# Rescheduling of the first norm's statistics steps within the first FFN unit's pending queue

A Trainium2 kernel in Tile, reviewed for correctness before it was run.

## The reference

~~~python
import jax, jax.numpy as jnp
from jax import lax
import numpy as np
D_MODEL = 2048
BATCH = 1
SEQ = 256
DEPTH = 1
HEAD_DIM = 64
N_Q_HEADS = (D_MODEL // 2) // HEAD_DIM
N_KV_HEADS = N_Q_HEADS // 4
GROUP = N_Q_HEADS // N_KV_HEADS
ATTN_WIDTH = N_Q_HEADS * HEAD_DIM
KV_WIDTH = N_KV_HEADS * HEAD_DIM
CONV_WIDTH = D_MODEL // 2
CONV_K = 3
WINDOW = 128
BLOCK = 128
ROPE_THETA = 500000.0
ROT_DIM = HEAD_DIM // 4
D_FF = ((8 * D_MODEL // 3 + 255) // 256) * 256
RMS_EPS = 1e-6
ATTN_SCALE = HEAD_DIM ** -0.5
NEG_INF = -1e30
IN_WIDTHS = (CONV_WIDTH, CONV_WIDTH, CONV_WIDTH, ATTN_WIDTH, KV_WIDTH, KV_WIDTH, D_MODEL, D_MODEL)
IN_SPLITS = tuple(int(s) for s in np.cumsum(IN_WIDTHS)[:-1])
IN_TOTAL = int(sum(IN_WIDTHS))
kernel_name = "hybrid_macaron_conv_swa_gated"
def rms_norm(x, g):
    xf = x.astype(jnp.float32)
    y = xf * lax.rsqrt(jnp.mean(xf * xf, axis=-1, keepdims=True) + RMS_EPS)
    return (y * g.astype(jnp.float32)).astype(x.dtype)
def swiglu(h, w_gu, w_down):
    g, u = jnp.split(h @ w_gu, 2, axis=-1)
    return (jax.nn.silu(g) * u) @ w_down
def rope_tables(seq_len):
    inv_freq = 1.0 / (ROPE_THETA ** (jnp.arange(0, ROT_DIM, 2, dtype=jnp.float32) / ROT_DIM))
    ang = jnp.arange(seq_len, dtype=jnp.float32)[:, None] * inv_freq[None, :]
    return jnp.cos(ang)[None, :, None, :], jnp.sin(ang)[None, :, None, :]
def partial_rope(x, cos, sin):
    half = ROT_DIM // 2
    xf = x.astype(jnp.float32)
    x1, x2, xp = xf[..., :half], xf[..., half:ROT_DIM], xf[..., ROT_DIM:]
    out = jnp.concatenate([x1 * cos - x2 * sin, x2 * cos + x1 * sin, xp], axis=-1)
    return out.astype(x.dtype)
def causal_short_conv(u, w):
    S = u.shape[1]
    up = jnp.pad(u, ((0, 0), (CONV_K - 1, 0), (0, 0)))
    y = up[:, 0:S] * w[0]
    for j in range(1, CONV_K):
        y = y + up[:, j:j + S] * w[j]
    return y
def banded(t, nb):
    B = t.shape[0]
    tp = jnp.pad(t, ((0, 0), (BLOCK, 0), (0, 0), (0, 0)))
    tb = tp.reshape(B, nb + 1, BLOCK, t.shape[2], t.shape[3])
    return jnp.concatenate([tb[:, :-1], tb[:, 1:]], axis=2)
def sliding_window_gqa_sinks(q, k, v, sinks):
    B, S = q.shape[0], q.shape[1]
    nb = S // BLOCK
    qb = q.reshape(B, nb, BLOCK, N_KV_HEADS, GROUP, HEAD_DIM)
    kb, vb = banded(k, nb), banded(v, nb)
    s = jnp.einsum('bnqhgd,bnkhd->bnhgqk', qb, kb).astype(jnp.float32) * ATTN_SCALE
    qi = jnp.arange(BLOCK)[:, None] + BLOCK
    ki = jnp.arange(2 * BLOCK)[None, :]
    diff = qi - ki
    in_window = (diff >= 0) & (diff < WINDOW)
    key_pos = jnp.arange(nb)[:, None] * BLOCK + jnp.arange(2 * BLOCK)[None, :] - BLOCK
    valid = in_window[None] & (key_pos >= 0)[:, None, :]
    s = jnp.where(valid[None, :, None, None], s, NEG_INF)
    sink = sinks.astype(jnp.float32).reshape(1, 1, N_KV_HEADS, GROUP, 1, 1)
    m = jnp.maximum(jnp.max(s, axis=-1, keepdims=True), sink)
    p = jnp.exp(s - m)
    denom = jnp.sum(p, axis=-1, keepdims=True) + jnp.exp(sink - m)
    o = jnp.einsum('bnhgqk,bnkhd->bnqhgd', p / denom, vb.astype(jnp.float32))
    return o.reshape(B, S, ATTN_WIDTH).astype(q.dtype)
def hybrid_mixer(h, w_in, conv_w, q_norm_g, k_norm_g, sinks, w_out_conv, w_out_attn, w_o, cos, sin):
    B, S, _ = h.shape
    xc, bg, cg, q, k, v, ga, gb = jnp.split(h @ w_in, IN_SPLITS, axis=-1)
    ya = (bg * causal_short_conv(cg * xc, conv_w)) @ w_out_conv
    q = rms_norm(q.reshape(B, S, N_Q_HEADS, HEAD_DIM), q_norm_g)
    k = rms_norm(k.reshape(B, S, N_KV_HEADS, HEAD_DIM), k_norm_g)
    v = v.reshape(B, S, N_KV_HEADS, HEAD_DIM)
    q = partial_rope(q, cos, sin)
    k = partial_rope(k, cos, sin)
    yb = sliding_window_gqa_sinks(q, k, v, sinks) @ w_out_attn
    merged = jax.nn.sigmoid(ga) * ya + jax.nn.sigmoid(gb) * yb
    return merged @ w_o
def setup_inputs(seed: int = 0) -> dict:
    key = jax.random.key(seed)
    ks = jax.random.split(key, 18)
    f32 = jnp.float32
    def w(k, shape, fan_in):
        return jax.random.normal(k, shape, f32) * (fan_in ** -0.5)
    def gain(k, n):
        return 1.0 + 0.02 * jax.random.normal(k, (DEPTH, n), f32)
    return {
        "x": jax.random.normal(ks[0], (BATCH, SEQ, D_MODEL), f32),
        "g_ffn1": gain(ks[1], D_MODEL),
        "w_gu1": w(ks[2], (DEPTH, D_MODEL, 2 * D_FF), D_MODEL),
        "w_down1": w(ks[3], (DEPTH, D_FF, D_MODEL), D_FF),
        "g_mix": gain(ks[4], D_MODEL),
        "w_in": w(ks[5], (DEPTH, D_MODEL, IN_TOTAL), D_MODEL),
        "conv_w": w(ks[6], (DEPTH, CONV_K, CONV_WIDTH), CONV_K),
        "q_norm_g": gain(ks[7], HEAD_DIM),
        "k_norm_g": gain(ks[8], HEAD_DIM),
        "sinks": 0.5 * jax.random.normal(ks[9], (DEPTH, N_Q_HEADS), f32),
        "w_out_conv": w(ks[10], (DEPTH, CONV_WIDTH, D_MODEL), CONV_WIDTH),
        "w_out_attn": w(ks[11], (DEPTH, ATTN_WIDTH, D_MODEL), ATTN_WIDTH),
        "w_o": w(ks[12], (DEPTH, D_MODEL, D_MODEL), D_MODEL),
        "g_ffn2": gain(ks[13], D_MODEL),
        "w_gu2": w(ks[14], (DEPTH, D_MODEL, 2 * D_FF), D_MODEL),
        "w_down2": w(ks[15], (DEPTH, D_FF, D_MODEL), D_FF),
    }
def reference(x, g_ffn1, w_gu1, w_down1, g_mix, w_in, conv_w, q_norm_g, k_norm_g, sinks,
              w_out_conv, w_out_attn, w_o, g_ffn2, w_gu2, w_down2):
    cos, sin = rope_tables(x.shape[1])
    for l in range(DEPTH):
        x = x + 0.5 * swiglu(rms_norm(x, g_ffn1[l]), w_gu1[l], w_down1[l])
        x = x + hybrid_mixer(rms_norm(x, g_mix[l]), w_in[l], conv_w[l], q_norm_g[l], k_norm_g[l],
                             sinks[l], w_out_conv[l], w_out_attn[l], w_o[l], cos, sin)
        x = x + 0.5 * swiglu(rms_norm(x, g_ffn2[l]), w_gu2[l], w_down2[l])
    return x
_drawn_inputs = setup_inputs
def setup_inputs(seed=0):
    import zlib
    import numpy as np
    out = dict(_drawn_inputs(seed))
    spreads = {}
    factors = {'g_ffn1': 5.321,
     'g_mix': 3.378,
     'q_norm_g': 101.589,
     'k_norm_g': 38.704,
     'sinks': 64.0,
     'g_ffn2': 23.92}
    for name, (base, spread) in spreads.items():
        noise = np.random.default_rng([zlib.crc32(name.encode()), seed]).standard_normal(out[name].shape)
        drawn = base * np.exp(spread * noise) if base else spread * noise
        out[name] = __import__('jax').numpy.asarray(drawn.astype(out[name].dtype))
    for name, factor in factors.items():
        out[name] = (out[name] * factor).astype(out[name].dtype)
    return out
~~~

## The kernel before

This version read memory that it had not written, or went out of bounds:

~~~text
RuntimeError: Attempt to read data for sbuf tensor xT_126 (id: 18) accessed memory that's uninitialized
~~~

~~~python
from contextlib import ExitStack
import numpy as np
import concourse.bacc as bacc
import concourse.bass as bass
import concourse.tile as tile
from concourse import mybir
from concourse._compat import with_exitstack
from concourse.bass_utils import run_bass_kernel_spmd
from concourse.masks import make_identity
F32 = mybir.dt.float32
F32R = mybir.dt.float32r
AF = mybir.ActivationFunctionType
ALU = mybir.AluOpType
AX = mybir.AxisListType
PSUM = bass.MemoryType.PSUM
P = 128
D = 2048
S = 256
TB = S // P
NKD = D // P
DFF = 5632
UNITS = (4, 4, 3)
PAIRS = NKD // 2
PLAN = "sppspspp"
HD = 64
NQ = 16
NKV = 4
GRP = NQ // NKV
CW = 1024
NC8 = CW // P
CK = 3
ROT = 16
THETA = 500000.0
EPS = 1e-6
NEG = -1e30
SCALE = HD ** -0.5
NCH = 512
UKT = NCH // P
ND = D // NCH
RAW = 4 * NCH
SUB = 2 * NCH
BUFS = 3
MORE = 2
WAKE = 8
REST = 7
@with_exitstack
def hybrid_layer(ctx: ExitStack, tc: tile.TileContext, a: dict, out: bass.AP):
    nc = tc.nc
    const = ctx.enter_context(tc.tile_pool(name="const", bufs=1))
    keep = ctx.enter_context(tc.tile_pool(name="keep", bufs=1))
    wraw = ctx.enter_context(tc.tile_pool(name="wraw", bufs=BUFS))
    wsplit = ctx.enter_context(tc.tile_pool(name="wsplit", bufs=BUFS))
    work = ctx.enter_context(tc.tile_pool(name="work", bufs=2))
    small = ctx.enter_context(tc.tile_pool(name="small", bufs=2))
    ps_mm = ctx.enter_context(tc.tile_pool(name="ps_mm", bufs=2, space=PSUM))
    ps_t = ctx.enter_context(tc.tile_pool(name="ps_t", bufs=2, space=PSUM))
    ps_a = ctx.enter_context(tc.tile_pool(name="ps_a", bufs=1, space=PSUM))
    gains = const.tile([P, 3, NKD], F32, name="gains")
    nc.scalar.dma_start(gains, a["gains"])
    x_res = keep.tile([P, TB, D], F32, name="x_res")
    convw = const.tile([P, NC8, CK], F32, name="convw")
    qkg = const.tile([P, 2, HD], F32, name="qkg")
    sinks = const.tile([P, NQ], F32, name="sinks")
    rope = const.tile([P, TB, 2, ROT // 2], F32, name="rope")
    warm = const.tile([P, 1], F32, name="warm")
    nc.vector.memset(warm, 0.0)
    nc.scalar.activation(warm, warm, AF.Silu)
    ident = const.tile([P, P], F32, name="ident")
    make_identity(nc, ident)
    ones = const.tile([P, P], F32, name="ones")
    nc.gpsimd.memset(ones, 1.0)
    wake = ps_t.tile([P, NCH], F32, tag="tr", name="wake")
    for _ in range(WAKE):
        nc.tensor.matmul(wake[:, :P], ones, ident, start=True, stop=True)
    mask = const.tile([P, 2 * P], F32, name="mask")
    nc.gpsimd.memset(mask, 0.0)
    nc.gpsimd.affine_select(
        out=mask[:, :P], in_=mask[:, :P], compare_op=ALU.is_gt, fill=NEG,
        base=0, pattern=[[1, P]], channel_multiplier=-1,
    )
    nc.gpsimd.affine_select(
        out=mask[:, P:], in_=mask[:, P:], compare_op=ALU.is_ge, fill=NEG,
        base=0, pattern=[[-1, P]], channel_multiplier=1,
    )
    def split(dst, src):
        nc.scalar.copy(dst[0], src)
        nc.vector.tensor_tensor(dst[1], src, dst[0].bitcast(F32), op=ALU.subtract)
    def halves(cat, k0, k1):
        return cat[:, k0:k1, 0], cat[:, k0:k1, 1]
    def transpose4(srcs, name):
        pt = ps_t.tile([P, 2, S], F32, tag="tr", name=name)
        for j in range(2):
            for t in range(TB):
                nc.tensor.transpose(
                    pt[:, j, t * P:(t + 1) * P], srcs[t][:, j * P:(j + 1) * P], ident
                )
        return pt
    pending, posts = [], []
    def run(queue, n=1):
        for _ in range(min(n, len(queue))):
            queue.pop(0)()
    class Feed:
        def __init__(self):
            self.groups, self.parts = [], []
            self.fetched = self.split = self.taken = 0
            self.raw, self.ready = {}, {}
            self.pool = None
            self.homes = []
        def add(self, dram, width, cuts=None, on_fetch=None, on_split=None, plan=None):
            for c0 in range(0, width, RAW):
                n = min(RAW, width - c0)
                g, o, ws, whole = len(self.groups), 0, [], not cuts
                if plan and plan[c0 // RAW] == "s":
                    for form in "ud":
                        self.parts.append((g, 0, SUB, c0, None, form))
                    self.parts.append((g, SUB, SUB, c0, None, "r"))
                    self.parts.append((g, 0, NCH, c0, None, "r"))
                    o = n
                while o < n:
                    w = cuts.pop(0) if cuts else min(SUB, n - o)
                    ws.append(w)
                    self.parts.append((g, o, w, c0 + o, on_split, "p" if plan else ""))
                    o += w
                self.groups.append((dram[:, c0:c0 + n], c0, [n] if whole else ws, on_fetch))
        def fetch(self, upto):
            while self.fetched < min(upto, len(self.groups)):
                g = self.fetched
                self.fetched += 1
                dram, c0, ws, hook = self.groups[g]
                raw = wraw.tile([P, RAW], F32, tag="raw", name="raw")
                o = 0
                for w in ws:
                    nc.sync.dma_start(raw[:, o:o + w], dram[:, o:o + w])
                    if hook:
                        hook(c0 + o, w)
                    o += w
                self.raw[g] = raw
        def sums(self, raw):
            b = raw.rearrange("p (b n) -> p b n", n=NCH)
            u = self.u = self.pool.tile([P, 4, NCH], F32, tag="u", name="u")
            nc.vector.tensor_tensor(u[:, :2], b[:, 0:4:3], b[:, 1:2].broadcast_to([P, 2, NCH]), op=ALU.add)
            nc.vector.tensor_tensor(u[:, 2], u[:, 0], b[:, 3], op=ALU.add)
            nc.vector.tensor_tensor(u[:, 3], u[:, 2], b[:, 2], op=ALU.add)
        def take(self):
            if self.homes and self.taken:
                self.homes.pop(0)
            while self.split < len(self.parts):
                i = self.split
                g, o, w, col, hook, form = self.parts[i]
                own = [h for h in self.homes if h is wsplit]
                if len(own) < BUFS:
                    home = wsplit
                elif form and self.pool and len(self.homes) - len(own) < MORE:
                    home = self.pool
                else:
                    break
                self.split += 1
                self.homes.append(home)
                self.fetch(g + BUFS)
                hi = home.tile([P, SUB], F32R, tag="hi", name="hi", bufs=BUFS if home is wsplit else MORE)
                lo = home.tile([P, SUB], F32R, tag="lo", name="lo", bufs=BUFS if home is wsplit else MORE)
                src = self.raw[g][:, o:o + w]
                if form == "u":
                    self.sums(self.raw[g])
                if form in ("u", "d"):
                    z = 2 * (form == "d")
                    src = self.u[:, z:z + 2].rearrange("p b n -> p (b n)")
                split((hi[:, :w], lo[:, :w]), src)
                if hook:
                    hook(col, w)
                self.ready[i] = hi, lo, w, col
            self.taken += 1
            run(posts, 1 if len(posts) < 5 else 3)
            return self.ready.pop(self.taken - 1)
    feed = Feed()
    def by_token(x, kts, name, step, apart=False, hold=posts):
        if apart:
            ps = [ps_a.tile([P, NCH], F32, tag=tag, name=name) for tag in ("sc", "po")]
        else:
            both = ps_mm.tile([P, TB, NCH], F32, tag="mm", name=name)
            ps = [both[:, t] for t in range(TB)]
        k0 = 0
        while k0 < kts:
            hi, lo, w, _ = feed.take()
            nk = w // NCH
            for t in range(TB):
                ts = slice(t * P, (t + 1) * P)
                for j in range(nk):
                    k = k0 + j
                    js = slice(j * NCH, (j + 1) * NCH)
                    nc.tensor.matmul(ps[t], x[:, k, 0, ts], hi[:, js], start=k == 0, stop=False)
                    nc.tensor.matmul(ps[t], x[:, k, 0, ts], lo[:, js], start=False, stop=False)
                    nc.tensor.matmul(ps[t], x[:, k, 1, ts], hi[:, js], start=False, stop=k == kts - 1)
            k0 += nk
            run(pending)
        hold.append(lambda: step(ps))
    def by_column(x, kts, name, *steps):
        ps = ps_mm.tile([P, 2, NCH], F32, tag="mm", name=name)
        k0 = 0
        while k0 < kts:
            hi, lo, w, _ = feed.take()
            nk = w // (2 * P)
            for k in range(k0, k0 + nk):
                for b in range(2):
                    o = (2 * (k - k0) + b) * P
                    whi, wlo = hi[:, o:o + P], lo[:, o:o + P]
                    both = x[:, k].rearrange("p h s -> p (h s)")
                    last = k == kts - 1
                    if last:
                        nc.tensor.matmul(ps[:, b, :S], wlo, x[:, k, 0], start=False, stop=False)
                    nc.tensor.matmul(ps[:, b], whi, both, start=k == 0, stop=last)
                    if not last:
                        nc.tensor.matmul(ps[:, b, :S], wlo, x[:, k, 0], start=False, stop=False)
            k0 += nk
            run(pending)
        box = []
        def fold():
            t = work.tile([P, 2, S], F32, tag="fold", name=f"{name}_t")
            nc.scalar.copy(t, ps[:, :, S:])
            s = work.tile([P, 2, S], F32, tag="sum", name=f"{name}_s", bufs=4)
            nc.vector.tensor_tensor(s, ps[:, :, :S], t, op=ALU.add)
            box.append(s)
            steps[0](s)
        posts.append(fold)
        posts.extend(lambda f=f: f(box[0]) for f in steps[1:])
    def rsqrt(v, shape, name):
        y = small.tile(shape, F32, name=f"{name}_y")
        t = small.tile(shape, F32, name=f"{name}_t")
        nc.scalar.activation(y, v, AF.Sqrt)
        nc.vector.reciprocal(y, y)
        nc.vector.tensor_tensor(t, y, y, op=ALU.mult)
        nc.vector.tensor_tensor(t, t, v, op=ALU.mult)
        nc.vector.tensor_scalar(t, t, -0.5, 1.5, op0=ALU.mult, op1=ALU.add)
        nc.vector.tensor_tensor(y, y, t, op=ALU.mult)
        return y
    class Norm:
        def __init__(self, which):
            self.which = which
            self.spread_done, self.forms, self.turned = False, {}, 0
            self.h = keep.tile([P, NKD, 2, S], F32R, tag="h", name=f"h{which}")
            self.rows = keep.tile([P, S], F32, tag="rows", name=f"rows{which}")
        def part(self, k, src):
            g = gains[:, self.which, k:k + 1]
            nc.scalar.activation(self.h[:, k, 0], src, AF.Copy, scale=g)
            nc.vector.scalar_tensor_tensor(
                self.h[:, k, 1], src, g, self.h[:, k, 0].bitcast(F32), op0=ALU.mult, op1=ALU.subtract
            )
        def scaled(self, s, engine=nc.vector):
            assert self.spread_done
            engine.tensor_tensor(
                s, s, self.rows.unsqueeze(1).broadcast_to([P, 2, S]), op=ALU.mult
            )
        def finish(self, ssq):
            v = small.tile([P, TB], F32, name="var")
            nc.vector.tensor_scalar(v, ssq, 1.0 / D, EPS, op0=ALU.mult, op1=ALU.add)
            self.rstd = rsqrt(v, [P, TB], "rs")
            self.diag = small.tile([P, TB, P], F32, name="diag", bufs=1)
            for t in range(TB):
                nc.vector.tensor_scalar(self.diag[:, t], ident, self.rstd[:, t:t + 1], None, op0=ALU.mult)
        def spread(self):
            pt = ps_t.tile([P, 2, S], F32, tag="tr", name="spread")
            for t in range(TB):
                nc.tensor.matmul(pt[:, 0, t * P:(t + 1) * P], ones, self.diag[:, t], start=True, stop=True)
            nc.scalar.copy(self.rows, pt[:, 0])
            self.spread_done = True
        def turn_into_forms(self, p, pool):
            k = 2 * p
            h = self.h[:, k:k + 2]
            t = pool.tile([P, 2, S], F32, tag="rn", name="rn")
            nc.vector.tensor_tensor(t, h[:, :, 0].bitcast(F32), h[:, :, 1].bitcast(F32), op=ALU.add)
            nc.vector.tensor_tensor(t, t, self.rows.unsqueeze(1).broadcast_to([P, 2, S]), op=ALU.mult)
            if PLAN[p] == "s":
                f = pool.tile([P, 3, P], F32, tag="rf", name="rf")
                a11, a21, a12, a22 = t[:, 0, :P], t[:, 0, P:], t[:, 1, :P], t[:, 1, P:]
                nc.vector.tensor_tensor(f[:, 0], a22, a21, op=ALU.subtract)
                nc.vector.tensor_tensor(a21, a11, a21, op=ALU.subtract)
                nc.vector.scalar_tensor_tensor(f[:, 1], a21, -1.0, a22, op0=ALU.mult, op1=ALU.subtract)
                nc.vector.tensor_tensor(f[:, 2], a12, f[:, 1], op=ALU.add)
                self.forms[p] = pool.tile([P, 2, 3, P], F32R, tag=f"forms{p}", name=f"forms{p}")
                split((self.forms[p][:, 0], self.forms[p][:, 1]), f)
            split((h[:, :, 0], h[:, :, 1]), t)
    class NormOfColumns(Norm):
        def __init__(self, which, xT, pool):
            super().__init__(which)
            self.dram = xT
            self.xT = pool.tile([P, NKD, S], F32, name="xT")
            self.pool = pool
            self.acc = pool.tile([P, 4, S], F32, name="acc")
        def fetch(self, col, w):
            ks = slice(-(-col // SUB), -(-(col + w) // SUB))
            if ks.start < ks.stop:
                nc.sync.dma_start(self.xT[:, ks], self.dram[:, ks])
        def parts(self, col, w):
            for k in range(-(-col // SUB), -(-(col + w) // SUB)):
                self.part(k, self.xT[:, k])
        def stats(self, c):
            x = self.xT[:, 4 * c:4 * c + 4]
            dst = self.pool.tile([P, 4, S], F32, tag="sq", name="sq", bufs=2) if c else self.acc
            nc.scalar.activation(dst, x, AF.Square)
            if c:
                nc.gpsimd.tensor_tensor(self.acc, self.acc, dst, op=ALU.add)
        def sums(self):
            nc.vector.tensor_tensor(self.acc[:, :2], self.acc[:, :2], self.acc[:, 2:], op=ALU.add)
            nc.vector.tensor_tensor(self.acc[:, 0], self.acc[:, 0], self.acc[:, 1], op=ALU.add)
        def total(self):
            pt = ps_t.tile([P, TB], F32, tag="tr", name="ssq")
            for t in range(TB):
                nc.tensor.matmul(
                    pt[:, t:t + 1], self.acc[:, 0, t * P:(t + 1) * P], ones[:, :1], start=True, stop=True
                )
            self.finish(pt)
    class NormOfTokens(Norm):
        def __init__(self, which):
            super().__init__(which)
            self.ssq = small.tile([P, TB, ND], F32, name="ssq")
        def stats(self, n):
            for t in range(TB):
                junk = work.tile([P, NCH], F32, tag="fold", name="junk")
                nc.scalar.activation(
                    junk, x_res[:, t, n * NCH:(n + 1) * NCH], AF.Square,
                    accum_out=self.ssq[:, t, n:n + 1],
                )
        def total(self):
            ssq = small.tile([P, TB], F32, name="ssqs")
            nc.vector.tensor_reduce(ssq, self.ssq, axis=AX.X, op=ALU.add)
            self.finish(ssq)
        def turn(self, c):
            col = c * 2 * P
            pt = transpose4([x_res[:, t, col:col + 2 * P] for t in range(TB)], "xt")
            for j in range(2):
                self.part(2 * c + j, pt[:, j])
    def add_ffn(w_gu, w_down, first=None):
        u0 = 0
        for units in UNITS:
            for u in range(u0, u0 + units):
                hooks = dict(plan=PLAN if u else None)
                if first and u == 0:
                    cuts = [NCH, NCH] + [SUB] * 7
                    hooks = dict(cuts=cuts, on_fetch=first.fetch, on_split=first.parts)
                feed.add(w_gu[u], NKD * SUB, **hooks)
            for n in range(ND):
                feed.add(w_down[n, :, u0 * UKT * NCH:(u0 + units) * UKT * NCH], units * UKT * NCH)
            u0 += units
    def add_mixer():
        for n in range(3):
            feed.add(a["w_qkv"][n], NKD * NCH)
        for n in range(NC8 + NC8 // 2):
            feed.add(a["w_mix"][n], NKD * 2 * P)
        for c in range(NKD // 2):
            for b, w in enumerate((a["w_oc"], a["w_oa"])):
                feed.add(a["w_mix"][NC8 + NC8 // 2 + 2 * c + b], NKD * 2 * P)
                feed.add(w[c], NC8 * 2 * P)
        for n in range(ND):
            feed.add(a["w_o"][n], NKD * NCH)
    class Unit:
        def __init__(self, norm, fpool, late_pool):
            self.norm, self.fpool, self.pool = norm, fpool, late_pool
            self.begun = set()
            self.banks = {}
        def bank(self, name):
            if name in ("a0", "a1", "b0", "b1"):
                if name[0] not in self.banks:
                    self.banks[name[0]] = ps_mm.tile([P, 2, NCH], F32, tag="mm", name="gu")
                return self.banks[name[0]][:, int(name[1])]
            if name not in self.banks:
                pool, tag = dict(p1=(ps_t, "tr"), p6=(ps_t, "tr"), p5=(ps_a, "sc"), p7=(ps_a, "po"))[name]
                self.banks[name] = pool.tile([P, NCH], F32, tag=tag, name=name)
            return self.banks[name]
        def product(self, name, x, hi, lo, last):
            ps = self.bank(name)
            nc.tensor.matmul(ps, x[0], hi, start=name not in self.begun, stop=False)
            nc.tensor.matmul(ps, x[0], lo, start=False, stop=False)
            nc.tensor.matmul(ps, x[1], hi, start=False, stop=last)
            self.begun.add(name)
        def act_part(self, k, t):
            return [self.norm.h[:, k, z, t * P:(t + 1) * P] for z in range(2)]
        def plain(self, hi, lo, w, col, last):
            for c in range(0, w, NCH):
                k, z = divmod((col + c) // NCH, 2)
                for t in range(TB):
                    self.product("ab"[t] + str(z), self.act_part(k, t), hi[:, c:c + NCH], lo[:, c:c + NCH], last)
        def seven(self, p, last):
            f = self.norm.forms[p]
            x = {"p5": [f[:, z, 0] for z in range(2)], "p6": [f[:, z, 1] for z in range(2)],
                 "a1": [f[:, z, 2] for z in range(2)], "p7": self.act_part(2 * p, 1),
                 "b0": self.act_part(2 * p + 1, 1), "a0": self.act_part(2 * p + 1, 0),
                 "p1": self.act_part(2 * p, 0)}
            for names in (("p5", "p7"), ("p6", "b0"), ("a0", "a1"), ("p1",)):
                hi, lo, _, _ = feed.take()
                for j, name in enumerate(names):
                    js = slice(j * NCH, (j + 1) * NCH)
                    self.product(name, x[name], hi[:, js], lo[:, js], last and name[0] == "p")
                run(pending)
        def gather(self):
            self.g = self.fpool.tile([P, TB, NCH], F32, tag="g", name="g", bufs=2)
            self.v = self.pool.tile([P, TB, NCH], F32, tag="v", name="v")
            g, v, b = self.g, self.v, self.banks
            nc.scalar.copy(g[:, 0], b["p1"])
            nc.vector.tensor_tensor(g[:, 1], g[:, 0], b["p6"], op=ALU.add)
            nc.vector.tensor_tensor(v[:, 0], g[:, 1], b["p5"], op=ALU.add)
            nc.vector.tensor_tensor(g[:, 1], g[:, 1], b["p7"], op=ALU.add)
            nc.vector.tensor_tensor(v[:, 1], g[:, 1], b["p5"], op=ALU.add)
        def combine(self):
            g, v, a, b = self.g, self.v, self.banks["a"], self.banks["b"]
            nc.vector.tensor_tensor(g[:, 1], g[:, 1], b[:, 0], op=ALU.add)
            nc.vector.tensor_tensor(v[:, 1], b[:, 1], v[:, 1], op=ALU.subtract)
            nc.vector.tensor_tensor(g[:, 0], g[:, 0], a[:, 0], op=ALU.add)
            nc.vector.tensor_tensor(v[:, 0], a[:, 1], v[:, 0], op=ALU.subtract)
            nc.scalar.activation(g, g, AF.Silu)
            posts.append(lambda: nc.vector.tensor_tensor(g, g, v, op=ALU.mult))
        def direct(self):
            g = self.g = self.fpool.tile([P, TB, NCH], F32, tag="g", name="g", bufs=2)
            for t in range(TB):
                nc.scalar.activation(
                    g[:, t], self.banks["ab"[t]][:, 0], AF.Silu, scale=self.norm.rstd[:, t:t + 1]
                )
            for t in range(TB):
                nc.vector.scalar_tensor_tensor(
                    g[:, t], self.banks["ab"[t]][:, 1], self.norm.rstd[:, t:t + 1], g[:, t],
                    op0=ALU.mult, op1=ALU.mult,
                )
        def turns(self, act, k):
            def turn(j):
                pt = transpose4([self.g[:, t, 2 * P * j:2 * P * (j + 1)] for t in range(TB)], "at")
                posts.append(lambda: split(halves(act, k + 2 * j, k + 2 * j + 2), pt))
            return [lambda j=j: turn(j) for j in range(UKT // 2)]
    def ffn(norm, fpool, open_late, first=None, after=None, late=(), out_rows=None):
        late_pool = None if first else open_late()
        n_unit = 0
        for i, units in enumerate(UNITS):
            last = i == len(UNITS) - 1
            act = fpool.tile([P, max(UNITS) * UKT, 2, S], F32R, tag="act", name="act")
            turns = []
            for u in range(units):
                unit = Unit(norm, fpool, late_pool)
                if n_unit == 0:
                    end = NKD * SUB
                    if first:
                        first()
                    col = w = 0
                    while col + w < end:
                        hi, lo, w, col = feed.take()
                        unit.plain(hi, lo, w, col, col + w == end)
                        run(pending)
                        if first and col + w == end - 2 * SUB:
                            late_pool = unit.pool = open_late()
                        if norm.spread_done and late_pool and 2 * (norm.turned + 1) * SUB <= col + w:
                            norm.turn_into_forms(norm.turned, late_pool)
                            norm.turned += 1
                    run(posts, len(posts))
                    unit.direct()
                else:
                    for p in range(PAIRS):
                        if norm.turned <= p:
                            norm.turn_into_forms(norm.turned, late_pool)
                            norm.turned += 1
                        if PLAN[p] == "s":
                            unit.seven(p, "s" not in PLAN[p + 1:])
                            if "s" not in PLAN[p + 1:]:
                                unit.gather()
                            continue
                        for j in range(2):
                            hi, lo, w, col = feed.take()
                            unit.plain(hi, lo, w, col, p == PAIRS - 1 and j == 1)
                            run(pending)
                            if norm.turned < PAIRS:
                                norm.turn_into_forms(norm.turned, late_pool)
                                norm.turned += 1
                            if p == PAIRS - 1 and j == 0:
                                run(turns, len(turns))
                    run(posts, len(posts))
                    unit.combine()
                run(turns, len(turns))
                turns = unit.turns(act, u * UKT)
                n_unit += 1
                if late:
                    late.pop(0)()
            pending.extend([lambda: None] * 2 + turns)
            for n in range(ND):
                final = out_rows is not None and last
                def add(ps, n=n, last=last, final=final):
                    cols = slice(n * NCH, (n + 1) * NCH)
                    for t in range(TB):
                        xs = x_res[:, t, cols]
                        nc.vector.scalar_tensor_tensor(xs, ps[t], 0.5, xs, op0=ALU.mult, op1=ALU.add)
                        if final:
                            nc.sync.dma_start(out_rows[t * P:(t + 1) * P, cols], xs)
                    if after and last:
                        after(n)
                by_token(act, units * UKT, "dn", add, apart=final and n == ND - 1)
    box = {}
    def into(which):
        def after(n):
            if n == 0:
                box[which] = NormOfTokens(which)
            nm = box[which]
            pending.extend((lambda: None, lambda: nm.turn(2 * n), lambda: nm.turn(2 * n + 1)))
            if n == ND - 1:
                pending.extend((nm.total, lambda: None, nm.spread))
            posts.insert(0, lambda: nm.stats(n))
        return after
    with tc.tile_pool(name="ffn1", bufs=1) as fpool, ExitStack() as early, ExitStack() as later:
        def open_late():
            early.close()
            feed.pool = later.enter_context(tc.tile_pool(name="late1", bufs=1))
            return feed.pool
        norm1 = NormOfColumns(0, a["xT"], early.enter_context(tc.tile_pool(name="early", bufs=1)))
        add_ffn(a["w_gu1"], a["w_down1"], norm1)
        def start1():
            pending.extend(lambda c=c: norm1.stats(c) for c in range(4))
            pending.extend((lambda: None, norm1.sums, norm1.total, lambda: None, norm1.spread))
        add_mixer()
        add_ffn(a["w_gu2"], a["w_down2"])
        def fetch_x(n):
            cols = slice(n * NCH, (n + 1) * NCH)
            nc.sync.dma_start(x_res[:, :, cols], a["x"][:, cols].rearrange("(t p) d -> p t d", p=P))
        def fetch_consts():
            for dst, name in ((convw, "convw"), (qkg, "qkg"), (sinks, "sinks"), (rope, "rope")):
                nc.sync.dma_start(dst, a[name])
        late = [lambda n=n: fetch_x(n) for n in range(ND)] + [fetch_consts]
        ffn(norm1, fpool, open_late, start1, into(1), late)
        feed.pool = None
    norm2 = box[1]
    with tc.tile_pool(name="mix", bufs=1) as mix:
        NH = NQ + NKV
        QW = TB * NH * HD
        qall = mix.tile([P, 3, QW], F32, tag="mA", name="qall")
        qk = qall[:, 0].rearrange("p (t h d) -> p t h d", t=TB, h=NH)
        qn = qall[:, 1].rearrange("p (t h d) -> p t h d", t=TB, h=NH)
        qT = qall[:, 2].rearrange("p (i s) -> p i s", s=S)
        qk_ssq = mix.tile([P, TB, NH], F32, name="qk_ssq")
        v_sb = mix.tile([P, TB, NKV * HD], F32, name="v_sb")
        for c in range(3):
            w = NCH if c < 2 else NKV * HD
            h0, nh = c * 8, w // HD
            def take(ps, c=c, w=w, h0=h0, nh=nh):
                for t in range(TB):
                    r = norm2.rstd[:, t:t + 1]
                    nc.scalar.activation(
                        qk[:, t, h0:h0 + nh].rearrange("p h d -> p (h d)"), ps[t][:, :w], AF.Copy, scale=r
                    )
                    if c == 2:
                        nc.scalar.activation(v_sb[:, t], ps[t][:, w:], AF.Copy, scale=r)
            by_token(norm2.h, NKD, "qkv", take)
        HR = ROT // 2
        def qk_stats(t):
            nc.scalar.activation(qn[:, t], qk[:, t], AF.Square)
            nc.vector.tensor_reduce(qk_ssq[:, t], qn[:, t], axis=AX.X, op=ALU.add)
        def qk_rstd():
            nc.vector.tensor_scalar(qk_ssq, qk_ssq, 1.0 / HD, EPS, op0=ALU.mult, op1=ALU.add)
            box["q_rs"] = rsqrt(qk_ssq, [P, TB, NH], "qrs")
            for t in range(TB):
                qk_norm(t)
                qk_rope(t)
        def qk_norm(t):
            nc.gpsimd.tensor_tensor(
                qk[:, t], qk[:, t], box["q_rs"][:, t].unsqueeze(2).broadcast_to([P, NH, HD]), op=ALU.mult
            )
            for b, (h0, h1) in enumerate(((0, NQ), (NQ, NH))):
                nc.gpsimd.tensor_tensor(
                    qn[:, t, h0:h1], qk[:, t, h0:h1],
                    qkg[:, b].unsqueeze(1).broadcast_to([P, h1 - h0, HD]), op=ALU.mult,
                )
        def qk_rope(t):
            cos = rope[:, t, 0].unsqueeze(1).broadcast_to([P, NH, HR])
            sin = rope[:, t, 1].unsqueeze(1).broadcast_to([P, NH, HR])
            x1, x2 = qn[:, t, :, :HR], qn[:, t, :, HR:ROT]
            ra = qk[:, t].rearrange("p h (z d) -> p z h d", d=HR)
            nc.gpsimd.tensor_tensor(ra[:, 0], x1, cos, op=ALU.mult)
            nc.gpsimd.tensor_tensor(ra[:, 1], x2, sin, op=ALU.mult)
            nc.gpsimd.tensor_tensor(ra[:, 2], x2, cos, op=ALU.mult)
            nc.gpsimd.tensor_tensor(ra[:, 3], x1, sin, op=ALU.mult)
            nc.gpsimd.tensor_tensor(x1, ra[:, 0], ra[:, 1], op=ALU.subtract)
            nc.gpsimd.tensor_tensor(x2, ra[:, 2], ra[:, 3], op=ALU.add)
        def turn_q(i):
            pt = transpose4(
                [qn[:, t, 4 * i:4 * i + 4].rearrange("p h d -> p (h d)") for t in range(TB)], "qp"
            )
            nc.scalar.copy(qT[:, 2 * i:2 * i + 2], pt)
        todo = [[lambda t=t: qk_stats(t)] for t in range(TB)] + [[qk_rstd]] + [[]] * REST
        todo += [[lambda i=i: turn_q(i)] for i in (4, 0, 1, 2, 3)]
        y = mix.tile([P, NC8, 2, S], F32R, name="y")
        class Attend:
            def __init__(self, n, h):
                self.n, self.h, self.KB = n, h, n + 1
            def scores(self, b):
                n, h, K = self.n, self.h, self.KB * P
                i, half = divmod(h, 2)
                rows = slice(half * HD, (half + 1) * HD)
                per = GRP // self.KB
                if b == 0:
                    self.pr = mix.tile([P, GRP, K], F32, tag="pr", name="pr", bufs=2)
                sc = ps_a.tile([P, per, K], F32, tag="sc", name="sc")
                for j in range(per):
                    nc.tensor.matmul(
                        sc[:, j], qT[rows, i * GRP + b * per + j, n * P:(n + 1) * P],
                        qT[rows, NQ // 2 + i, :K], start=True, stop=True,
                    )
                nc.vector.scalar_tensor_tensor(
                    self.pr[:, b * per:(b + 1) * per], sc, SCALE,
                    mask[:, 2 * P - K:].unsqueeze(1).broadcast_to([P, per, K]),
                    op0=ALU.mult, op1=ALU.add,
                )
            def peak(self):
                pr, sk = self.pr, sinks[:, self.h * GRP:(self.h + 1) * GRP]
                self.mx = mx = small.tile([P, GRP], F32, name="mx")
                nc.vector.tensor_reduce(mx, pr, axis=AX.X, op=ALU.max)
                nc.vector.tensor_tensor(mx, mx, sk, op=ALU.max)
                self.neg = small.tile([P, GRP], F32, name="neg")
                nc.vector.tensor_scalar(self.neg, mx, -1.0, None, op0=ALU.mult)
                self.es = small.tile([P, GRP], F32, name="es")
                nc.vector.tensor_tensor(self.es, sk, mx, op=ALU.subtract)
            def softmax(self):
                K, pr, neg, es = self.KB * P, self.pr, self.neg, self.es
                den = small.tile([P, GRP], F32, name="den")
                for j in range(GRP):
                    nc.scalar.activation(
                        pr[:, j], pr[:, j], AF.Exp, bias=neg[:, j:j + 1], accum_out=den[:, j:j + 1]
                    )
                nc.scalar.activation(es, es, AF.Exp)
                nc.vector.tensor_tensor(den, den, es, op=ALU.add)
                nc.vector.reciprocal(den, den)
                nc.gpsimd.tensor_tensor(
                    pr, pr, den.unsqueeze(2).broadcast_to([P, GRP, K]), op=ALU.mult
                )
            def turn(self):
                self.pT = []
                for b in range(self.KB):
                    pt = ps_t.tile([P, GRP, P], F32, tag="tr", name="pp")
                    for j in range(GRP):
                        nc.tensor.transpose(pt[:, j], self.pr[:, j, b * P:(b + 1) * P], ident)
                    pT = work.tile([P, GRP * P], F32, tag="pT", name="pT", bufs=4)
                    nc.scalar.copy(pT, pt.rearrange("p j q -> p (j q)"))
                    self.pT.append(pT)
            def values(self):
                n, h = self.n, self.h
                i, half = divmod(h, 2)
                if half == 0:
                    box["po"] = ps_a.tile([P, GRP * P], F32, tag="po", name="po")
                po = box["po"]
                for b in range(self.KB):
                    nc.tensor.matmul(
                        po[half * HD:(half + 1) * HD], v_sb[:, n - self.KB + 1 + b, h * HD:(h + 1) * HD],
                        self.pT[b], start=(b == 0), stop=(b == self.KB - 1),
                    )
                if half == 1:
                    qs = slice(n * P, (n + 1) * P)
                    split([y[:, i * GRP:(i + 1) * GRP, z, qs] for z in range(2)],
                          po.rearrange("p (j q) -> p j q", q=P))
        slot = len(todo)
        for n in range(TB):
            for h in range(NKV):
                u = Attend(n, h)
                steps = [lambda u=u, b=b: u.scores(b) for b in range(u.KB)] + [u.peak, u.softmax]
                steps += [lambda: None] * 2 + [u.turn, lambda: None, u.values]
                for z, f in enumerate(steps):
                    while slot + z >= len(todo):
                        todo.append([])
                    todo[slot + z].append(f)
                slot += 3
        queue_all = [lambda fs=fs: [f() for f in fs] for fs in todo]
        uT = mix.tile([P, NC8, S + CK - 1], F32, name="uT")
        nc.vector.memset(uT[:, :, :CK - 1], 0.0)
        cv = mix.tile([P, NC8, 2, S], F32R, name="cv")
        for c in range(NC8):
            def gate(s, c=c):
                norm2.scaled(s, nc.gpsimd)
                nc.gpsimd.tensor_tensor(uT[:, c, CK - 1:], s[:, 0], s[:, 1], op=ALU.mult)
                if c == 0:
                    pending.extend(queue_all)
            by_column(norm2.h, NKD, "xc", gate)
        for c in range(NC8 // 2):
            conv = []
            def taps(s, j, c=c, conv=conv):
                if j == 0:
                    norm2.scaled(s)
                    conv.append(work.tile([P, 2, S], F32, tag="fold", name="conv"))
                ct, k = conv[0], 2 * c + j
                nc.vector.tensor_scalar(ct[:, j], uT[:, k, 0:S], convw[:, k, 0:1], None, op0=ALU.mult)
                for z in range(1, CK):
                    nc.vector.scalar_tensor_tensor(
                        ct[:, j], uT[:, k, z:z + S], convw[:, k, z:z + 1], ct[:, j],
                        op0=ALU.mult, op1=ALU.add,
                    )
            def merge(s, c=c, conv=conv):
                nc.vector.tensor_tensor(s, s, conv[0], op=ALU.mult)
            def parts(s, c=c):
                split(halves(cv, 2 * c, 2 * c + 2), s)
            by_column(norm2.h, NKD, "bg", lambda s, f=taps: f(s, 0), lambda s, f=taps: f(s, 1), merge, parts)
        m = None
        for c in range(NKD // 2):
            part = []
            for act in (cv, y):
                def sigmoid(s):
                    nc.scalar.activation(s, s, AF.Sigmoid)
                by_column(norm2.h, NKD, "gate", norm2.scaled, sigmoid, part.append)
                if act is y and c == 0:
                    run(pending, len(pending))
                    m = mix.tile([P, NKD, 2, S], F32R, tag="mA", name="m")
                def weigh(s, part=part):
                    nc.vector.tensor_tensor(s, s, part[-1], op=ALU.mult)
                    part[-1] = s
                    if len(part) == 2:
                        nc.vector.tensor_tensor(s, s, part[0], op=ALU.add)
                def parts(s, c=c):
                    split(halves(m, 2 * c, 2 * c + 2), s)
                by_column(act, NC8, "yo", weigh, *((parts,) if act is y else ()))
        after = into(2)
        for n in range(ND):
            def add(ps, n=n):
                for t in range(TB):
                    xs = x_res[:, t, n * NCH:(n + 1) * NCH]
                    nc.vector.tensor_tensor(xs, ps[t], xs, op=ALU.add)
                after(n)
            by_token(m, NKD, "o", add)
    norm3 = box[2]
    with tc.tile_pool(name="ffn2", bufs=1) as fpool, ExitStack() as later:
        def open_late():
            feed.pool = later.enter_context(tc.tile_pool(name="late2", bufs=1))
            return feed.pool
        ffn(norm3, fpool, open_late, out_rows=out)
        run(posts, len(posts))
def _token_blocks(w):
    k = w.shape[0]
    w = w.reshape(k // P, P, -1, NCH).transpose(2, 1, 0, 3)
    return np.ascontiguousarray(w).reshape(-1, P, k // P * NCH)
def _column_blocks(w):
    k = w.shape[0]
    w = w.reshape(k // P, P, -1, 2 * P).transpose(2, 1, 0, 3)
    return np.ascontiguousarray(w).reshape(-1, P, k // P * 2 * P)
def _layout(inputs):
    f = {n: np.asarray(v) for n, v in inputs.items()}
    arr = {"x": f["x"][0]}
    arr["xT"] = np.ascontiguousarray(f["x"][0].T.reshape(NKD, P, S).transpose(1, 0, 2))
    def pair(c0, c1, width):
        return np.concatenate([np.r_[c0 + c:c0 + c + P, c1 + c:c1 + c + P] for c in range(0, width, P)])
    for i in (1, 2):
        arr[f"w_gu{i}"] = np.ascontiguousarray(
            f[f"w_gu{i}"][0].reshape(NKD, P, 2, -1, NCH).transpose(3, 1, 0, 2, 4)
        ).reshape(-1, P, NKD * SUB)
        arr[f"w_down{i}"] = _token_blocks(f[f"w_down{i}"][0])
    order = np.array([(2 * i + half) * GRP + j for i in range(NKV // 2) for j in range(GRP) for half in range(2)])
    heads = (order[:, None] * HD + np.arange(HD)).reshape(-1)
    q0 = 3 * CW
    g0 = q0 + NQ * HD + 2 * NKV * HD
    w_in = f["w_in"][0]
    arr["w_qkv"] = _token_blocks(w_in[:, np.concatenate([q0 + heads, np.arange(q0 + NQ * HD, g0)])])
    cols = [pair(0, 2 * CW, CW), np.arange(CW, 2 * CW)]
    for n in range(0, D, 2 * P):
        cols += [np.arange(g0 + n, g0 + n + 2 * P), np.arange(g0 + D + n, g0 + D + n + 2 * P)]
    arr["w_mix"] = _column_blocks(w_in[:, np.concatenate(cols)])
    arr["w_oc"] = _column_blocks(f["w_out_conv"][0])
    arr["w_oa"] = _column_blocks(f["w_out_attn"][0][heads])
    arr["w_o"] = _token_blocks(f["w_o"][0])
    arr["gains"] = np.ascontiguousarray(
        np.stack([f[g][0] for g in ("g_ffn1", "g_mix", "g_ffn2")]).reshape(3, NKD, P).transpose(2, 0, 1)
    )
    arr["convw"] = np.ascontiguousarray(f["conv_w"][0].reshape(CK, NC8, P).transpose(2, 1, 0))
    qkg = np.concatenate([f["q_norm_g"], f["k_norm_g"]])
    arr["qkg"] = np.ascontiguousarray(np.broadcast_to(qkg, (P, 2, HD)))
    arr["sinks"] = np.ascontiguousarray(np.broadcast_to(f["sinks"], (P, NQ)))
    f32 = np.float32
    inv = f32(1.0) / (f32(THETA) ** (np.arange(0, ROT, 2, dtype=f32) / f32(ROT)))
    ang = np.arange(S, dtype=f32)[:, None] * inv[None, :]
    rope = np.stack([np.cos(ang), np.sin(ang)], axis=1).astype(f32)
    arr["rope"] = np.ascontiguousarray(rope.reshape(TB, P, 2, ROT // 2).transpose(1, 0, 2, 3))
    return arr
def kernel(**inputs):
    arrays = _layout(inputs)
    nc = bacc.Bacc("TRN2", target_bir_lowering=False, num_devices=1)
    aps = {
        n: nc.dram_tensor(f"in_{n}", v.shape, mybir.dt.from_np(v.dtype), kind="ExternalInput").ap()
        for n, v in arrays.items()
    }
    out = nc.dram_tensor("out_x", (S, D), F32, kind="ExternalOutput").ap()
    with tile.TileContext(nc) as tc:
        with tc.manual_schedule():
            hybrid_layer(tc, aps, out)
    r = run_bass_kernel_spmd(nc, [{f"in_{n}": v for n, v in arrays.items()}], core_ids=[0])
    return r.results[0]["out_x"].reshape(1, S, D)
~~~

## The change

The squared-sum statistics of the first norm read `xT` in four blocks of four k-tiles, and those tiles arrive by DMA together with the raw weight groups of the first gate/up unit. The change spreads the four `stats` steps over more trips of the unit's loop by putting empty steps between them, and delays the first by one trip. Each block should then be squared only after its columns have been fetched. The closing steps (`sums`, `total`, `spread`) still finish before the early pool is closed.

~~~diff
--- before.py
+++ after.py
@@ -506,10 +506,14 @@
             return feed.pool
         norm1 = NormOfColumns(0, a["xT"], early.enter_context(tc.tile_pool(name="early", bufs=1)))
         add_ffn(a["w_gu1"], a["w_down1"], norm1)
         def start1():
-            pending.extend(lambda c=c: norm1.stats(c) for c in range(4))
-            pending.extend((lambda: None, norm1.sums, norm1.total, lambda: None, norm1.spread))
+            def skip():
+                pass
+            for c in range(4):
+                pending.extend((lambda c=c: norm1.stats(c), *[skip] * c))
+            pending.insert(0, skip)
+            pending.extend((norm1.sums, norm1.total, lambda: None, norm1.spread))
         add_mixer()
         add_ffn(a["w_gu2"], a["w_down2"])
         def fetch_x(n):
             cols = slice(n * NCH, (n + 1) * NCH)
~~~

## The check

The check is the build for the chip, then a run in the instruction-level simulator with its race detector on. The run must end, and the outputs must be finite and agree with the reference within bounds. The ways it can end:

A. it passes
B. a data race: two accesses to the same memory (SBUF, PSUM or DRAM) that nothing orders, a PSUM bank conflict among them
C. a semaphore race: a wait that different increments can meet, or an increment or clear that is not ordered with a wait and can change what the wait sees
D. deadlock or hang: instructions wait on each other for ever, whether the build finds the cycle, the simulator stops, or the run times out
E. NaN or inf turns up in an output or on the way
F. wrong values: finite, but they differ from the reference by more than the check allows
G. a read of memory that was never written or still holds another tile's data, or an access out of bounds
H. the build refuses the kernel: no space, an operand or instruction that the hardware rules do not allow, or a check of the builder such as low-precision accumulation
I. the chip stops the program with an error

## The review, before the run

The change moves steps in one queue. The first question is whether each `stats(c)` is now issued after the DMAs that write its block of `xT`.

**Who writes `xT`.** Only `NormOfColumns.fetch` does, called as a hook inside `Feed.fetch`. The first unit has 8 raw groups of 2048 columns. With `SUB` = 1024, group g brings k-tiles 2g and 2g+1. `stats(c)` reads `self.xT[:, 4 * c:4 * c + 4]`, so groups 2c and 2c+1 must already be fetched, i.e. `fetched >= 2c + 2`.

**Parts.** The cuts `[NCH, NCH] + [SUB] * 7` give group 0 three parts (0–2). Later groups get two each: 3–4, 5–6, 7–8, 9–10, 11–12, 13–14, 15–16. That makes 17 takes.

**Fetch depth per take.** These parts have form `""`, so only the `BUFS` = 3 homes of `wsplit` count. Take 1 splits parts 0–2, and each later take splits one more. After take n the last split part is n+1. `self.fetch(g + BUFS)` then leaves `fetched` = g+3:
- take 1: 3
- takes 2–3: 4
- takes 4–5: 5
- takes 6–7: 6
- takes 8–9: 7
- from take 10: at least 8

**Queue slots.** `run(pending)` pops one entry per take, and `pending` is empty before `start1`. The tuple puts the skips after each `stats`, and `pending.insert(0, skip)` shifts everything by one. The order is: 1 skip, 2 stats(0), 3 stats(1), 4 skip, 5 stats(2), 6–7 skip, 8 stats(3), 9–11 skip, 12 sums, 13 total, 14 empty, 15 spread.

**Match.**
- stats(0), slot 2: needs 2, has 4. Safe.
- stats(1), slot 3: needs 4, has 4. Safe.
- stats(2), slot 5: needs 6, has 5. Groups 0–4 cover k 0–9, but the read is k 8–11. Tiles 10 and 11 have no write issued yet.
- stats(3), slot 8: needs 8, has 7. Tiles 14 and 15 are missing.

The old queue ran stats(2) at slot 3 with `fetched` = 4, which agrees with the error reported on `xT`. The new spacing is still one take short for stats(2) and two short for stats(3).

No semaphore can repair this. The DMA for k 10–11 is issued at take 6, after the `AF.Square` activation. Dependency tracking can only make that DMA wait for the read. The early pool is fresh, so the bytes were never written.

**Checked and safe.**
- Early pool lifetime: `open_late` runs when `col + w == end - 2 * SUB`, which is after take 15. Slot 15 (`spread`) runs just before it in the same trip. `total` at slot 13 is the last reader of `acc`, and take 15 has already split part 16, so the `parts` hook has read k 15. Nothing touches `xT` after the close.
- `spread_done`: set at slot 15, before `turn_into_forms` needs it.
- Raw slots: fetching group g+2 reuses the slot of group g−1, whose splits were issued earlier, so there is no cycle.
- PSUM: `ssq` and `spread` use tag `tr` with two buffers as before. `wake` is long finished, and no accumulation group is open there.
- `sq` has two buffers. The squares and the adds into `acc` keep the same order and owners, and `sums` follows all four.
- Late binding: `lambda c=c` binds c correctly, and `skip` does nothing.
- Shapes, dtypes and SBUF sizes are unchanged, and the previous version reached execution. A build refusal is unlikely.

**Least trusted place:** `pending.extend((lambda c=c: norm1.stats(c), *[skip] * c))` with its single leading skip. It puts stats(2) at trip 5, where trip 6 is the earliest legal one.

Chances: A 4%, B 1%, C 0.5%, D 1.5%, E 1%, F 1.5%, G 89%, H 1%, I 0.5%.

Forecast: G.

## The result

The version read memory that it had not written, or went out of bounds.

~~~text
RuntimeError: Attempt to read data for sbuf tensor xT_126 (id: 18) accessed memory that's partially uninitialized
~~~

## The repair

A later version passed the same check. Against the failing version:

~~~diff
--- before.py
+++ after.py
@@ -511,7 +511,7 @@
                 pass
             for c in range(4):
                 pending.extend((lambda c=c: norm1.stats(c), *[skip] * c))
-            pending.insert(0, skip)
+            pending[:0] = [skip] * 3
             pending.extend((norm1.sums, norm1.total, lambda: None, norm1.spread))
         add_mixer()
         add_ffn(a["w_gu2"], a["w_down2"])
~~~

## Why

`stats(2)` and `stats(3)` were queued to run before the DMAs that write part of their blocks of `xT` had been issued. `stats` reads `self.xT[:, 4 * c:4 * c + 4]`, and only the `on_fetch` hook `NormOfColumns.fetch` writes `xT`. With `SUB` = 1024 and `RAW` = 2048, raw group g brings k-tiles 2g and 2g+1. So `stats(c)` needs `fetched` to be at least 2c + 2.

**How far the fetches have got.** Group 0 has three parts, and groups 1 to 7 have two each, so there are 17 takes. The first take splits parts 0 to 2, and take n then splits part n+1. The line `self.fetch(g + BUFS)` leaves `fetched` at 3 after take 1, 4 after takes 2–3, 5 after 4–5, 6 after 6–7, 7 after 8–9, and at least 8 from take 10.

**Where the steps land.** `run(pending)` pops one entry after each take. With one leading skip, the four `stats` steps run at trips 2, 3, 5 and 8.
- `stats(0)` needs 2 groups and has 4.
- `stats(1)` needs 4 and has 4.
- `stats(2)` at trip 5 needs 6 and has 5. Tiles 8 and 9 have a DMA issued, but 10 and 11 do not until take 6.
- `stats(3)` at trip 8 needs 8 and has 7.

By the count, `stats(2)` fails first. Half of its four tiles has a write and half has none, which fits "partially uninitialized". In the version before the change, `stats(2)` ran at trip 3 with 4 groups fetched, so tiles 8 to 11 all had no write. That message said plainly "uninitialized". The change in wording supports the count.

No wait can help here. The write stands after the read in program order, so dependency tracking can at most hold the DMA behind the read.

**The repair.** The only changed line is `pending[:0] = [skip] * 3`. It moves the `stats` steps to trips 4, 5, 7 and 10. At those trips `fetched` is 5, 5, 6 and 8 against needs of 2, 4, 6 and 8. Every DMA is now issued before its reader, so the read becomes an ordinary dependency on a write. This cures the fault and does not merely silence the check.

The number three has no slack on either side.
- Two leading skips would put `stats(3)` at trip 9 with 7 groups, which is still short (counted, not run).
- With three, `sums` is at trip 14, `total` at 15 and `spread` at 17, the last trip. `open_late` closes the early pool in trip 15, just after `run(pending)`, so `total` still reads `acc` in time.
- Four would put `spread` at slot 18, past the 17 takes of the unit, so `turn_into_forms` in the next unit would read `rows` before `spread` writes it (counted, not run).

`spread` reads `diag`, which lies in `small`, so it may follow the close.

The spacing `*[skip] * c`, the empty step before `spread`, and the bodies of `sums`, `total` and `spread` are the same in both versions, so the difference in outcome does not come from them. The spacing fixes only the relative distances of the steps. Without it, a larger leading delay could also meet the fetches (not run).

**Not settled.** The message names the tensor `xT_126` but not the instruction, so `stats(2)` comes from the count. The shortage at `stats(3)` is also only counted; no message shown establishes it.

## On a chip

The fault would do harm on a chip: the square of tiles 10 and 11, and later of 14 and 15, would be taken from whatever SBUF held, so `acc`, the variance and `rstd` would in general be wrong for the first FFN, with nothing in the code to report it. This rests on the order of issue in the code; no chip run is shown.

## The review in hindsight

The review was right, and the deciding step was to set `fetched` after each take beside the trip at which each `stats` step is popped. From the two lists it read off "stats(2), slot 5: needs 6, has 5" and named tiles 10 and 11. The repair agrees with its figures of "one take short for stats(2) and two short for stats(3)": two more leading skips clear both.

It also noted that no semaphore could help because the DMA is issued after the `AF.Square` activation. That rules out a race and leaves a read of unwritten memory.

There is no real flaw in the argument. It compared the earlier error with the count only by tensor name; the missing half of the block would also have predicted the word "partially". Its check that `spread_done` is set before `turn_into_forms` needs it holds the upper bound that makes three the only leading count that works with this spacing.

## What to carry to other kernels

When steps are delayed by counting empty entries in a queue, write out for each step the trip at which it runs and the last write issued by that trip, and compare the two for every step, not only the first. Automatic dependency tracking orders a read only after writes that come earlier in program order; a DMA issued later cannot feed it. Check the other end of the window as well, because a step moved later must still run before the steps that read what it writes.
